# A change to a kernel

A Trainium2 kernel in raw Bass. Each change is traced through the code before it is run; then its result is given, and at the end why.

## The inputs

From the reference program:

~~~python
D_MODEL = 1024
BATCH = 1
SEQ = 256
DEPTH = 2
CHUNK = 64
N_MIXERS = 2
MIX_WIDTH = D_MODEL // 2
SGU_CHUNK = 128
SGU_HEADS = 4
SGU_HEAD_DIM = MIX_WIDTH // SGU_HEADS
CONV_WIDTH = 3
N_MEM = 256
XA_HEADS = 4
XA_HEAD_DIM = MIX_WIDTH // XA_HEADS
N_EXPERTS = 16
N_GROUPS = 4
GROUP_SIZE = N_EXPERTS // N_GROUPS
TOP_K = 2
D_EXPERT = D_MODEL // 2
N_A = (DEPTH + 1) // 2
N_B = DEPTH // 2
ALPHA = (2 * DEPTH) ** 0.25
BETA = (8 * DEPTH) ** -0.25
LN_EPS = 1e-5
H_A = 8
NOPE = 64
ROPE_D = 32
V_A = 64
Q_LORA = 256
KV_LORA = 128
W_A = H_A * V_A
H_B = 8
HD_B = 64
W_B = H_B * HD_B
H_C = 8
HD_C = 64
W_C = H_C * HD_C
DECAY_LORA = 64
AAA_LORA = 64
MV_LORA = 32
SHIFT_COLS = 3 * W_C + DECAY_LORA + AAA_LORA
ROPE_THETA = 10000.0
Q_BLOCK = 128
RWKV_DECAY_SCALE = 0.606531
GN_EPS = 64e-5
EPS = 1e-6
NEG_INF = -1e30
IN_SIZES = (Q_LORA, KV_LORA, ROPE_D, W_A,
            W_B, W_B, W_B, H_B, W_B,
            SHIFT_COLS, W_C,
            3 * D_MODEL)
IN_COLS = sum(IN_SIZES)
def setup_inputs(seed=0):
    out = dict(first_inputs(seed))
    for name, value in second_inputs(seed + 1).items():
        if name != "x":
            out[name + "_2"] = value
    return out
def setup_inputs(seed=0):
    import zlib
    import numpy as np
    out = dict(_drawn_inputs(seed))
    spreads = {}
    factors = {'sgu_ln_g': 3.352,
     'sgu_b': 2.82,
     'mla_qa_g_2': 8.0,
     'mla_kva_g_2': 8.0,
     'mla_q_g_2': 8.0,
     'mla_knope_g_2': 8.0,
     'mla_krope_g_2': 8.0,
     'fox_q_g_2': 8.0,
     'fox_k_g_2': 8.0,
     'rwkv_k_k_2': 4.502,
     'rwkv_lnx_g_2': 6.327,
     'rwkv_lnx_b_2': 6.379}
    for name, (base, spread) in spreads.items():
        noise = np.random.default_rng([zlib.crc32(name.encode()), seed]).standard_normal(out[name].shape)
        drawn = base * np.exp(spread * noise) if base else spread * noise
        out[name] = __import__('jax').numpy.asarray(drawn.astype(out[name].dtype))
    for name, factor in factors.items():
        out[name] = (out[name] * factor).astype(out[name].dtype)
    return out
~~~

## The kernel

This version passes the check below. Parts that the changes do not touch are left out, as marked.

~~~python
import concourse.bass as bass
from concourse import mybir
from contextlib import ExitStack
P = 128
T = 256
TT = T // P
D = 1024
KD = D // P
MIX = 512
KM = MIX // P
NHX = 4
XSCALE = P ** -0.5
NE, NG, GS = 16, 4, 4
F = 512
DEPTH = 2
ALPHA = (2 * DEPTH) ** 0.25
LN_EPS, RMS_EPS, GN_EPS = 1e-5, 1e-6, 64e-5
NH = 8
HC = 64
# ... lines 20 to 26 left out
NPAIR = NE // 2
SLOTS_OF = 64
HALF_SLOT = SLOT // 2
NSLOT = 15
NEARLY = 1
PAIR_UNITS = 12
UNITS = NPAIR * PAIR_UNITS
# ... lines 34 to 60 left out
NRAW = 4
NHIGH = 3
# ... lines 63 to 67 left out
C_ID, C_BLOCK, C_TRI, C_ONES, C_LEV = [P * n for n in range(5)]
# ... lines 69 to 90 left out
def two_blocks(nc, x0, x0T, memT0, sguT, wfirst0, wfirst1, wmoe, wsecond, lora, rw, consts, colp, rowa, lnrows, rows2, out):
# ... lines 92 to 95 left out
    MUL, ADD, SUB, MAX, MIN = ALU.mult, ALU.add, ALU.subtract, ALU.max, ALU.min
    ctx = ExitStack()
    with ctx:
        def sb(name, n):
            return ctx.enter_context(nc.sbuf_tensor(name, [P, n], f32))[:, :]
        semaphores = {}
        def sem(name):
            if name not in semaphores:
                semaphores[name] = ctx.enter_context(nc.semaphore(name))
            return semaphores[name]
        def v3(ap, a):
            return ap.rearrange("p (a b) -> p a b", a=a)
# ... lines 108 to 110 left out
        def reduced(name, at, *shape):
            n = 1
            for d in shape:
                n *= d
            ap = nc.alloc_sbuf_tensor_at(name, [P, n], f32r, offset=at)[:, :]
            return v3(ap, shape[0]) if len(shape) == 2 else ap
        ring_at = -(-nc.sbuf_base // 32) * 32
        ring = sb("ring", 7 * HALF_SLOT)
        low_at = -(-nc.sbuf_base // 32) * 32
        xT_raw = v3(sb("xT_raw", KD * T), KD)
# ... lines 121 to 126 stand in the diff
        y_nat = v3(wide[:, 0:TT * D], TT)
        xT_hi = reduced("xT_hi", wide_at + 4 * TT * D, KD, T)
        xT_lo = reduced("xT_lo", low_at, KD, T)
        apart_hi = reduced("apart_hi", wide_at + 4 * TT * D, HALF_SLOT)
        catT_lo = reduced("catT_lo", low_at, KD, T)
        rows_at = -(-nc.sbuf_base // 32) * 32
# ... lines 133 to 142 left out
        ARENA = 24112
        arena_at = -(-nc.sbuf_base // 32) * 32
        arena = sb("arena", ARENA)
        banks = [ctx.enter_context(nc.psum_tensor(f"bank{b}", [P, 512], f32)) for b in range(8)]
# ... lines 147 to 171 left out
        ident = mat(C_ID)
        def per_channel(ap, n):
            return bc(ap.unsqueeze(2), P, ap.shape[1], n)
# ... lines 175 to 177 left out
        S_MX, S_NM, S_SUM, S_RS = small[:, 92:108], small[:, 108:124], small[:, 124:140], small[:, 140:156]
        S_SC, S_COMB = small[:, 160:192], small[:, 192:224]
        S_CHOSEN, S_LATE = small[:, 224:256], small[:, 560:592]
        S_RANKS = small[:, 264:304]
        S_VALS = small[:, 640:680]
        S_GSC, S_SEL = S_VALS[:, 0:TT * NG], S_VALS[:, TT * NG:]
        S_GRANK, S_RANK = S_RANKS[:, 0:TT * NG], S_RANKS[:, TT * NG:]
# ... lines 185 to 190 stand in the diff
        S_TOLD = small[:, 604:606]
        c1 = Carve()
        memT_hi = reduced("memT_hi", arena_at, KD, T)
        c1.at += KD * T
        rowa_sb = c1(NROWA)
        mem_at = c1.at
# ... lines 197 to 210 left out
        memT_raw = c1(KD, T)
        memT_lo = reduced("memT_lo", arena_at + 4 * memT_at, KD, T)
        bgT = uT
        ce = Carve(base1)
        og_at = ce.at
# ... lines 216 to 221 stand in the diff
        tok_slots = [ce(HALF_SLOT) for n in range(2)]
        put = [reduced(f"put{b}", arena_at + 4 * (ce.at + b * T), T) for b in range(2)]
# ... lines 224 to 241 stand in the diff
                 ring[:, NRAW * HALF_SLOT:(NRAW + 1) * HALF_SLOT], ring[:, (NRAW + 1) * HALF_SLOT:(NRAW + 2) * HALF_SLOT],
                 wide[:, 0:HALF_SLOT], xT_raw.rearrange("p a b -> p (a b)"), wide[:, HALF_SLOT:SLOT],
                 y_moe.rearrange("p a b -> p (a b)")]
# ... lines 245 to 254 stand in the diff
        rlT, klT, vlT = sh[:, 0:4, :], sh[:, 4:8, :], sh[:, 8:12, :]
        norm_row = arena[:, mem_at:mem_at + D]
        assert mem_at + D <= base1 and mem_at + D <= c2.at
# ... lines 258 to 287 left out
        lw, aa, kk = (lw0, v3(rows[:, 0:MIX], 4)), (aa0, v3(rows[:, MIX:2 * MIX], 4)), (kk0, t1)
# ... lines 289 to 338 left out
        bank_free = [sem(f"bank_free{b}") for b in range(8)]
        dve_step, act_step = sem("dve_step"), sem("act_step")
        class Counts:
# ... lines 342 to 347 left out
            def sends(self, s):
                first = 1 if s in bank_free else 0
                self.sent[s.name] = self.sent.get(s.name, first) + 1
                self.last, self.value = s, self.sent[s.name]
                return 1
# ... lines 353 to 367 left out
            def used(self, b):
                return self.uses[b] + 1
# ... lines 370 to 377 left out
        def _(sp):
            n = 0
            def load(src, at):
                nonlocal n
                width = PIECES[n][0]
                if n >= NRAW:
# ... lines 384 to 390 stand in the diff
            sp.dma_start(memT_raw, memT0).then_inc(sem("memT_loaded"), 16)
            at = 0
            for i in range(DEPTH):
                for u in range(FIRST_PIECES[i] - (2 if i else 0)):
                    at = load((wfirst0, wfirst1)[i], at)
                    if n == 2:
                        sp.dma_start(xT_raw, x0T).then_inc(sem("xT_loaded"), 16)
                    if n == NRAW:
                        sp.dma_start(x_nat, x0).then_inc(sem("x_loaded"), 16)
                    if n == PIECE_AT["wo1a"]:
                        sp.wait_ge(sem("x_ready"), 2)
# ... lines 402 to 410 stand in the diff
                        sp.wait_ge(sem("attended"), i + 1)
                        if slot in (3, 4):
                            sp.wait_ge(sem("tok_ready"), i + 1)
                    elif slot in RAW_SLOT:
                        r = RAW_SLOT.index(slot)
                        sp.wait_ge(sem("piece_free"), n - (n - 1 - r) % NRAW)
# ... lines 417 to 430 left out
                    sp.wait_ge(sem("put_full"), 4 * NPAIR * (i + 1))
# ... lines 432 to 447 left out
        def _(pe_eng):
# ... lines 449 to 479 left out
            def carry(ins):
                if owed[0]:
                    owed[0] -= 1
                    ins.then_inc(sem("unit_free"), 1)
            def busy(b, n):
                pe_eng.wait_ge(bank_free[b], pe.used(b))
                for _ in range(n):
                    mm(banks[b][:, :], ident, cst[:, 0:4 * P])
# ... lines 488 to 586 left out
            for i in range(DEPTH):
# ... lines 588 to 603 left out
                if i == 0:
# ... lines 605 to 610 left out
                    for c in range(TT):
                        pe_eng.wait_ge(bank_free[c], pe.reuse(c))
                        bank = banks[c]
# ... lines 614 to 658 left out
                else:
                    parts = []
                    for tt in range(TT):
                        tok = slice(tt * P, (tt + 1) * P)
# ... lines 663 to 700 left out
                busy(4, 3)
                pe_eng.wait_ge(sem("chosen_ready"), pe.next("chosen_ready"))
                pe_eng.wait_ge(bank_free[0], pe.reuse(0))
                bank = banks[0]
                chosen = [S_CHOSEN[:, tt * NE:(tt + 1) * NE] for tt in range(TT)]
                mm(bank[:, 0:NE], mat(C_TRI), chosen[0])
# ... lines 707 to 769 stand in the diff
                        w = unit(p, u)
                        for kk in range(2):
# ... lines 772 to 786 stand in the diff
                def up(p):
                    if p:
                        pe_eng.wait_ge(sem("h_ready"), NPAIR * i + p)
                    hidden(p, 4, banks[4]).then_inc(sem("up_full"), 1)
                def turn(p):
# ... lines 792 to 801 stand in the diff
                    pe_eng.wait_ge(sem("hT_ready"), g + 1)
                    if p:
                        pe_eng.wait_ge(sem("og_second"), 2 * g)
                    if p == last:
                        keep(3)
                    for k in range(KM):
                        w = unit(p, 8 + k)
                        for n in range(2):
                            for m in range(2):
                                own = slice(64 * m, 64 * m + 64)
                                ins = nc.tensor.matmul(banks[(7, 3)[n]][own, :], hT[:, k, own], w[:, n, m, :], start=k == 0, stop=k == KM - 1)
                                if n == 0 and m == 0:
                                    carry(ins)
                            if k == KM - 1:
# ... lines 816 to 843 stand in the diff
                            at = (4 * half + k) * P
                            ins = nc.tensor.transpose(banks[b][:, k * P:(k + 1) * P], x_nat[:, tt, at:at + P], ident)
                        ins.then_inc(sem(kind + "turned"), 1)
                    pe_eng.wait_ge(sem(kind + "tokens_ready"), 4)
                    for p in range(NPAIR):
                        pe_eng.wait_ge(sem(kind + "loaded"), 16 * (PAIR_UNITS * p + 8))
                        for m in range(2):
                            for tt in range(TT):
                                q, tok = (2 * p + m) * TT + tt, slice(tt * P, (tt + 1) * P)
# ... lines 853 to 855 left out
                                    pe_eng.wait_ge(sem(kind + "hT_ready"), q)
# ... lines 857 to 866 left out
                        pe_eng.wait_ge(sem(kind + "hT_ready"), 2 * TT * (p + 1))
# ... lines 868 to 885 left out
            def scores(kdim, used):
                for h in range(NH):
# ... lines 888 to 892 left out
                    bank = banks[b]
# ... lines 894 to 924 left out
            def merge_values(name, split):
# ... lines 926 to 928 left out
                for n in range(2):
                    w = [v3(half, 4) for half in piece(name, n)]
                    for tt in range(TT):
                        b, tok = n + 2 * tt, slice(tt * P, (tt + 1) * P)
# ... lines 933 to 970 left out
            for l in range(DEPTH):
# ... lines 972 to 1103 left out
                for tt in range(TT):
# ... lines 1105 to 1162 left out
                    for h in range(NH):
                        par, j = h % 2, h // 2
                        ps, cols = slice(64 * par, 64 * par + 64), slice(j * HC, (j + 1) * HC)
# ... lines 1166 to 1198 left out
                    for j in range(4):
                        cols = slice(j * HC, (j + 1) * HC)
# ... lines 1201 to 1208 left out
                    for c in range(1 - tt, 2):
                        before = states[2 * tt + c - 1]
                        for j in range(4):
                            cols = slice(j * HC, (j + 1) * HC)
# ... lines 1213 to 1227 left out
        def _(act_eng):
# ... lines 1229 to 1246 left out
            def high_to(name, more=2):
                end = min(PIECE_AT[name] + more, last_piece)
                while act.pieces < end:
# ... lines 1250 to 1255 left out
                    act_eng.wait_ge(sem(f"piece_raw{u % NRAW}"), 16 * (u // NRAW + 1))
                    if split == APART:
                        act_eng.wait_ge(sem("piece_free"), PIECE_AT["xt"] + 2)
                    elif h >= NHIGH:
# ... lines 1260 to 1266 stand in the diff
            def tok_high(i):
                act_eng.wait_ge(sem("tok_product"), i + 1)
                nc.scalar.activation(catT_hi[:, 4 * i:4 * i + 4, :], uT, ACT.Copy).then_inc(sem("tok_high"), 1)
            act_eng.wait_ge(sem("memT_loaded"), 16)
            nc.scalar.activation(memT_hi, memT_raw, ACT.Copy).then_inc(sem("memT_high"), 1)
            for i in range(DEPTH):
# ... lines 1273 to 1342 left out
                    roots(2)
                if i + 1 < DEPTH:
# ... lines 1345 to 1364 stand in the diff
                    act_eng.wait_ge(sem("gate_full"), g + 1)
# ... lines 1366 to 1376 stand in the diff
                        high_to(("q1", "lat.0")[i], 1 + i)
                    for half, b in enumerate((7, 3)):
                        act_eng.wait_ge(sem(("down_first", "down_second")[half]), g + 1)
                        nc.scalar.activation(og_hi[:, half * 512:(half + 1) * 512], banks[b][:, :], ACT.Copy).then_inc(sem("og_first"), 1)
                act_eng.wait_ge(sem("spill_known"), i + 1)
                spilt = act_eng.value_load(spill_info[0:1, 0:1], min_val=0, max_val=NE)
                with act_eng.If(spilt > 0):
                    kind = f"spill{i}_"
# ... lines 1385 to 1397 left out
                        nc.scalar.activation(hT_spill[:, q % (2 * TT), :, :], v3(banks[7][:, :], KM), ACT.Copy).then_inc(sem(kind + "hT_ready"), 1)
# ... lines 1399 to 1440 left out
            def y_high(l, tt):
                tok = slice(tt * P, (tt + 1) * P)
# ... lines 1443 to 1615 left out
        def _(dve_eng):
# ... lines 1617 to 1695 left out
            for i in range(DEPTH):
# ... lines 1697 to 1720 left out
                for h in range(NHX):
                    dve_eng.wait_ge(sem("exp_done"), dve.next("exp_done"))
                    v.reciprocal(S_RS[:, 2 * h:2 * h + 2], S_SUM[:, 2 * h:2 * h + 2]).then_inc(dve_step, dve.sends(dve_step))
                    dve_eng.wait_ge(dve.last, dve.value)
                    v.tensor_tensor(xsc[:, h, :, :], xsc[:, h, :, :], per_channel(S_RS[:, 2 * h:2 * h + 2], T), MUL).then_inc(sem("p_ready"), dve.sends(sem("p_ready")))
                low_to(later)
# ... lines 1727 to 1732 stand in the diff
                    low_to("kvv0")
                    dve_eng.wait_ge(sem("gelu_done"), dve.next("gelu_done"))
# ... lines 1735 to 1791 left out
                else:
                    for tt in range(TT):
# ... lines 1794 to 1804 left out
                        v.scalar_tensor_tensor(y_nat[:, tt, :], y_nat[:, tt, :], S_MV[:, 2 * tt:2 * tt + 1], rows[:, 0:D], SUB, MUL).then_inc(dve_step, dve.sends(dve_step))
                        root_at(tt)
# ... lines 1807 to 1812 stand in the diff
                v.tensor_copy(S_SC, banks[1][:, 0:TT * NE]).then_inc(bank_free[1], dve.sends(bank_free[1]))
                dve_eng.wait_ge(dve.last, dve.value)
                pairs = v3(S_BIG[:, 0:48], TT * NG)
                v.tensor_tensor(pairs[:, :, 0:3], sel4[:, :, 1:4], bc(sel4[:, :, 0:1], P, TT * NG, 3), ADD).then_inc(dve_step, dve.sends(dve_step))
                v.tensor_tensor(pairs[:, :, 3:5], sel4[:, :, 2:4], bc(sel4[:, :, 1:2], P, TT * NG, 2), ADD).then_inc(dve_step, dve.sends(dve_step))
                v.tensor_tensor(pairs[:, :, 5:6], sel4[:, :, 3:4], sel4[:, :, 2:3], ADD).then_inc(dve_step, dve.sends(dve_step))
# ... lines 1819 to 1821 left out
                def ranks(vals, a, dst):
                    other = bc(vals.unsqueeze(2), P, a, GS, GS)
                    own = bc(vals.unsqueeze(3), P, a, GS, GS)
# ... lines 1825 to 1845 left out
                v.reciprocal(S_RS[:, 0:TT], S_RS[:, 0:TT]).then_inc(dve_step, dve.sends(dve_step))
                dve_eng.wait_ge(bank_full[0], dve.next(("full", 0)))
                v.tensor_tensor(S_KEY, banks[0][:, 0:TT * NE], S_CHOSEN, MUL).then_inc(dve_step, dve.sends(dve_step))
                v.tensor_scalar(S_CNT, banks[0][:, TT * NE:TT * NE + NE], SLOTS_OF + 0.5, None, ALU.is_gt).then_inc(bank_free[0], dve.sends(bank_free[0]))
                dve_eng.wait_ge(dve.last, dve.value)
                def picks(first, last):
# ... lines 1852 to 1895 stand in the diff
                    for half, b in enumerate((7, 3)):
                        dve_eng.wait_ge(sem("og_first"), 2 * g + half + 1)
                        cols = slice(half * 512, (half + 1) * 512)
                        v.tensor_tensor(og_lo[:, cols], banks[b][:, :], og_hi[:, cols], SUB).then_inc(sem("og_second"), 1)
                dve_eng.wait_ge(sem("spill_known"), i + 1)
# ... lines 1901 to 1910 stand in the diff
                        at = q % TT * NE + q // TT
                        v.scalar_tensor_tensor(hh, banks[4][:, :], S_LATE[:, at:at + 1], hh, MUL, MUL).then_inc(sem(kind + "h_ready"), 1)
                    dve_eng.wait_ge(sem(kind + "pair_done"), NPAIR)
# ... lines 1914 to 1916 left out
                        dve_eng.wait_ge(sem("put_full"), 4 * (NPAIR * (i + 1) - 1) + 2 * n + tt + 1)
# ... lines 1918 to 1990 left out
            def shift(l, first, tiles, dcol=dcol):
# ... lines 1992 to 1994 left out
                for m in range(tiles):
                    mu = 12 + l * CP_LAYER + first + m
                    ins = v.scalar_tensor_tensor(sh[:, first + m, :], dcol[:, m, :], col[:, mu:mu + 1], pcol[:, m, 1:T + 1], MUL, ADD)
# ... lines 1998 to 2004 left out
            def softmax(scales, between=None):
                for half in range(2):
                    for h in range(4 * half, 4 * half + 4):
# ... lines 2008 to 2012 left out
                        for tt, cols in ((0, slice(0, P)), (1, slice(P, 3 * P))):
                            ins = v.scalar_tensor_tensor(Pm[:, h, cols], banks[b][:, cols], scales[:, tt * NH + h:tt * NH + h + 1],
# ... lines 2015 to 2490 left out
    for at, f in ((C_COS, np.cos), (C_SIN, np.sin)):
# ... lines 2492 to 2495 left out
    own, other = np.arange(GS)[:, None], np.arange(GS)[None, :]
# ... lines 2497 to 2519 left out
    first = [cat([across(w_kv[0][:, 0:512]), across(w_in[0][:, 1024:1536]), across(w_in[0][:, 0:512]), tiles(w_in[0][:, 512:1024]),
                  tiles(w_kv[0][:, 512:1024]), across(w_kv[1][:, 0:512])] + w_o[0] + [tiles(w_kv[1][:, 512:1024])]),
             cat([across(w_in[1][:, 1536:2048])] + [across(w_in[1][:, n:n + 512]) for n in (0, 512, 1024)] + [w_o[1][n][:, lo:lo + HALF_SLOT] for lo in (HALF_SLOT, 0) for n in range(2)])]
# ... lines 2523 to 2528 left out
    at = np.cumsum([0, LAT, MIX, MIX, MIX, MIX, NH, MIX, MIX, MIX, MIX, 128, MIX])
    c_lat, c_ga, c_fq, c_fk, c_fv, c_ff, c_gb, c_r, c_k, c_v, c_wa, c_gc, c_mg = at
    second, lora, cols, rows2 = [], [], [], []
# ... lines 2532 to 2554 left out
    tokens = a["x"][0]
# ... lines 2556 to 2572 left out
~~~

## The check

Each version is built for the chip and then run in the instruction-level simulator with its race detector on. The run must end, and the outputs must be finite and agree with the reference within bounds. A version can fail by a data race, a semaphore race, a deadlock, NaN or inf, wrong values, a read of memory that it has not written, or a refusal by the build. The simulator fills memory that was never written with NaN and refuses most reads of bytes that still belong to an earlier tile.

## Change 1, to the kernel above

~~~diff
--- before.py
+++ after.py
@@ -121,6 +121,7 @@
         assert low_at == ring_at + 4 * 7 * HALF_SLOT
         cst = sb("cst", NCONST)
         col = sb("col", NCOLP)
+        x_nat_at = -(-nc.sbuf_base // 32) * 32
         x_nat = v3(sb("x_nat", TT * D), TT)
         wide_at = -(-nc.sbuf_base // 32) * 32
         wide = sb("wide", SLOT)
@@ -185,6 +186,9 @@
         S_BIG, S_BIG2 = small[:, 304:432], small[:, 432:560]
         S_KEY, S_CG, S_CNT = small[:, 680:712], small[:, 712:720], small[:, 720:736]
         S_TURN = small[0:NE, 304:560]
+        ident_r = ctx.enter_context(nc.sbuf_tensor("ident_r", [P, P], f32r))[:, :]
+        comb_hi = ctx.enter_context(nc.sbuf_tensor("comb_hi", [P, TT * NE], f32r))[:, :]
+        comb_lo = ctx.enter_context(nc.sbuf_tensor("comb_lo", [P, TT * NE], f32r))[:, :]
         spill_info = ctx.enter_context(nc.sbuf_tensor("spill_info", [P, 2], mybir.dt.int32))[:, :]
         S_POOL = small[:, 608:610]
         S_MARK = small[:, 600:604]
@@ -216,6 +220,7 @@
         og_hi = reduced("og_hi", arena_at + 4 * og_at, D)
         og_lo = reduced("og_lo", arena_at + 4 * (og_at + D), D)
         ce.at += 2 * D
+        pick_at = ce.at
         pick = ce(TT, NE * SLOTS_OF)
         assert ce.at <= vv_at
         ce = Carve(vv_at)
@@ -224,18 +229,27 @@
         ce.at += 2 * T
         assert ce.at <= xsc_at
         ce = Carve()
-        now = ce(KD, P)
+        now = ce(KD, 2 * P)
+        assert ce.at <= KD * T
+        scratch = arena[:, 0:2 * 40 * GS]
         hh = ce(F)
         hT = ce(KM, P)
-        assert ce.at <= KD * T
+        last_chunk_at = ce.at
+        assert last_chunk_at + 512 <= mem_at - NE
         ce = Carve(memT_at)
         y_moe = ce(TT, D)
-        scratch = ce(2 * 40 * GS)
         far_at = ARENA - HALF_SLOT
-        assert ce.at <= far_at
+        x_chunks = []
+        for c in range(2 * TT):
+            at = ce.at + 512 * c if c < 3 else last_chunk_at
+            assert c == 3 or at + 512 <= far_at
+            x_chunks.append(reduced(f"x_hi{c}", arena_at + 4 * at, 512))
+        x_lo = reduced("x_lo", x_nat_at, TT, D)
+        pick_r = reduced("pick_r", arena_at + 4 * pick_at, TT, NE * SLOTS_OF)
         xT_spill = v3(arena[:, og_at:og_at + KD * T], KD)
         hT_spill = v4(arena[:, og_at + KD * T:og_at + 2 * KD * T], 4, KM)
         LAST_PUT = (0, 1, 2, 6)
+        TURN_BANK = (0, 6)
         slots = [arena[:, far_at:far_at + HALF_SLOT], arena[:, xsc_at:xsc_at + HALF_SLOT], arena[:, xsc_at + HALF_SLOT:memT_at],
                  tok_slots[0], tok_slots[1],
                  ring[:, (NRAW + 2) * HALF_SLOT:(NRAW + 3) * HALF_SLOT], raw[2], raw[3], raw[0], raw[1],
@@ -245,10 +259,11 @@
         RAW_SLOT, HIGH_SLOT = (8, 9, 6, 7), (10, 11, 5)
         EARLY, NORMED, TOKENS = (0, 1, 2, 3, 4), 12, (13, 14)
         SPILL_SLOTS = EARLY + (NORMED,) + TOKENS
-        SLOT_OF = list(range(NSLOT + NEARLY)) + [(u - NEARLY) % NSLOT for u in range(NSLOT + NEARLY, UNITS)]
-        LOADS = [SLOT_OF.count(slot) for slot in range(NSLOT + NEARLY)]
-        LOAD_NO = [SLOT_OF[:u].count(SLOT_OF[u]) + 1 for u in range(UNITS)]
-        LAST_USE = [max(u for u in range(UNITS) if SLOT_OF[u] == slot) for slot in range(NSLOT + NEARLY)]
+        FILLED = ((0, 1, 2, 3, 4, 6, 7, 10, 8, 11, 9, 5, 12, 13, 14), tuple(range(NSLOT)))
+        SLOT_OF = [list(order) + [NSLOT] + [order[(u - NEARLY) % NSLOT] for u in range(NSLOT + NEARLY, UNITS)] for order in FILLED]
+        LOADS = [SLOT_OF[0].count(slot) for slot in range(NSLOT + NEARLY)]
+        LOAD_NO = [[of[:u].count(of[u]) + 1 for u in range(UNITS)] for of in SLOT_OF]
+        LAST_USE = [[max(u for u in range(UNITS) if of[u] == slot) for slot in range(NSLOT + NEARLY)] for of in SLOT_OF]
         c2 = Carve()
         gates = c2(2, 4, T)
         sh = c2(13, T)
@@ -384,7 +399,7 @@
                     sp.wait_ge(sem("piece_free"), n - NRAW + 1)
                 for i in range(DEPTH):
                     if 0 <= n - sum(FIRST_PIECES[0:i + 1]) < NRAW:
-                        sp.wait_ge(sem("unit_free"), UNITS * i + LAST_USE[RAW_SLOT[n % NRAW]] + 1)
+                        sp.wait_ge(sem("unit_free"), UNITS * i + LAST_USE[i][RAW_SLOT[n % NRAW]] + 1)
                 sp.dma_start(raw[n % NRAW][:, 0:width], src[:, at:at + width]).then_inc(sem(f"piece_raw{n % NRAW}"), 16)
                 n += 1
                 return at + width
@@ -402,9 +417,9 @@
                         for slot in (0, NSLOT):
                             sp.dma_start(slots[slot], wmoe[i, slot, :, :]).then_inc(sem(f"unit_full{slot}"), 16)
                 for u in range(UNITS):
-                    slot = SLOT_OF[u]
+                    slot = SLOT_OF[i][u]
                     if u >= NSLOT + NEARLY:
-                        sp.wait_ge(sem("unit_free"), UNITS * i + max(w for w in range(u) if SLOT_OF[w] == slot) + 1)
+                        sp.wait_ge(sem("unit_free"), UNITS * i + max(w for w in range(u) if SLOT_OF[i][w] == slot) + 1)
                     elif i and slot in (0, NSLOT):
                         continue
                     elif slot in EARLY:
@@ -707,63 +722,72 @@
                 for at, second in ((NE, C_TRI), (2 * NE, C_ONES)):
                     mm(bank[:, at:at + NE], mat(C_ONES), chosen[0], stop=False)
                     mm(bank[:, at:at + NE], mat(second), chosen[1], start=False, full=0 if at > NE else None)
-                def gather(p, half):
+                taken = 4 * (NPAIR - 1) * i
+                def gather(p, n):
+                    d, pairs = NPAIR // 2 * i + p // 2, slice(p * P, (p + 2) * P)
+                    b = (0, 1, 3, 7)[n] if p == 0 else n % 2
+                    if p == 0 and n == 0:
+                        busy(4, 1)
+                        pe_eng.wait_ge(sem("routed"), 3 * i + 1)
+                        for other in range(8):
+                            pe_eng.wait_ge(bank_free[other], pe.used(other))
+                    elif p and n == 0:
+                        pe_eng.wait_ge(sem("routed"), 3 * i + 3)
+                        pe_eng.wait_ge(sem("put_taken"), taken + 4 * (p - 1))
+                    elif p and n > 1:
+                        pe_eng.wait_ge(sem(("tokens_first", "tokens_second")[n - 2]), 2 * d + 1)
+                    for kk in range(2):
+                        k, o = 2 * n + kk, banks[b][:, kk * 2 * P:(kk + 1) * 2 * P]
+                        cols = slice(k % 4 * P, (k % 4 + 1) * P)
+                        for tt in range(TT):
+                            ins = nc.tensor.matmul(o, x_chunks[2 * tt + k // 4][:, cols], pick_r[:, tt, pairs], start=tt == 0, stop=False)
+                            if kk == 0 and tt == 0:
+                                carry(ins)
+                            ins = nc.tensor.matmul(o, x_lo[:, tt, k * P:(k + 1) * P], pick_r[:, tt, pairs], start=False, stop=tt == 1)
+                    ins.then_inc(sem("gather_full"), 1)
+                def turn_picks(p):
                     g, pair = NPAIR * i + p, slice(p * P, (p + 1) * P)
-                    if half == 0:
-                        if p == 0:
-                            busy(4, 1)
-                            pe_eng.wait_ge(sem("slots_ready"), i + 1)
-                            for b in range(8):
-                                pe_eng.wait_ge(bank_free[b], pe.used(b))
-                        else:
-                            pe_eng.wait_ge(sem("picks_ready"), i + 1)
-                            pe_eng.wait_ge(sem("tokens_first"), g)
-                            pe_eng.wait_ge(sem("tokens_second"), g)
-                        if p > 1:
-                            pe_eng.wait_ge(sem("put_taken"), 4 * (NPAIR - 1) * i + 4 * (p - 1))
-                    for k4 in range(4):
-                        k, o = 4 * half + k4, banks[half][:, k4 * P:(k4 + 1) * P]
-                        for tt in range(TT):
-                            ins = nc.tensor.matmul(o, x_nat[:, tt, k * P:(k + 1) * P], pick[:, tt, pair], start=tt == 0, stop=tt == 1)
-                            if k4 == 0 and tt == 0:
-                                carry(ins)
-                    ins.then_inc(sem("gather_full"), 1)
-                    if half == 0:
-                        return
                     if p == 0:
-                        pe_eng.wait_ge(sem("comb_ready"), i + 1)
+                        pe_eng.wait_ge(sem("routed"), 3 * i + 2)
                     else:
+                        pe_eng.wait_ge(sem("routed"), 3 * i + 3)
                         pe_eng.wait_ge(sem("put_ready"), g)
                         pe_eng.wait_ge(sem("sums_ready"), 2 * g)
+                        if p > 1:
+                            pe_eng.wait_ge(sem("put_taken"), taken + 4 * (p - 2) + 2)
                     for tt in range(TT):
                         four = tt * NE + p // 2 * GS
-                        nc.tensor.matmul(banks[2][:, T:T + GS], pick[:, tt, pair], S_COMB[:, four:four + GS], start=tt == 0, stop=tt == 1)
+                        ins = nc.tensor.matmul(banks[2][:, T:T + GS], pick_r[:, tt, pair], comb_hi[:, four:four + GS], start=tt == 0, stop=False)
+                        if tt == 0:
+                            carry(ins)
+                        nc.tensor.matmul(banks[2][:, T:T + GS], pick_r[:, tt, pair], comb_lo[:, four:four + GS], start=False, stop=tt == 1)
                     for tt in range(TT):
-                        ins = nc.tensor.transpose(banks[2][:, tt * P:(tt + 1) * P], pick[:, tt, pair], ident)
-                    ins.then_inc(sem("gather_full"), 1)
-                def put_pair(p, kept=False):
+                        ins = nc.tensor.matmul(banks[2][:, tt * P:(tt + 1) * P], pick_r[:, tt, pair], ident_r, start=True, stop=True)
+                    ins.then_inc(sem("comb_full"), 1)
+                def put_half(p, half, kept=False):
                     g = NPAIR * i + p
                     if not kept:
                         pe_eng.wait_ge(sem("put_ready"), g + 2)
                         pe_eng.wait_ge(sem("sums_ready"), 2 * (g + 2))
-                    for half in range(2):
-                        pe_eng.wait_ge(sem("og_first"), 2 * g + half + 1)
-                        cols = slice(half * 512, (half + 1) * 512)
-                        for n in (half, half + 2):
-                            tok = slice(n // 2 * P, (n // 2 + 1) * P)
-                            ins = nc.tensor.matmul(banks[LAST_PUT[n]][:, :], put[p % 2][:, tok], og_hi[:, cols], start=not kept, stop=False)
-                            carry(ins)
-                        pe_eng.wait_ge(sem("og_second"), 2 * g + half + 1)
-                        for n in (half, half + 2):
-                            tok = slice(n // 2 * P, (n // 2 + 1) * P)
-                            nc.tensor.matmul(banks[LAST_PUT[n]][:, :], put[p % 2][:, tok], og_lo[:, cols],
-                                             start=False, stop=True).then_inc(sem("put_full"), 1)
+                        if p:
+                            pe_eng.wait_ge(sem("put_taken"), taken + 4 * p)
+                    pe_eng.wait_ge(sem("og_first"), 2 * g + half + 1)
+                    cols = slice(half * 512, (half + 1) * 512)
+                    for n in (half, half + 2):
+                        tok = slice(n // 2 * P, (n // 2 + 1) * P)
+                        ins = nc.tensor.matmul(banks[LAST_PUT[n]][:, :], put[p % 2][:, tok], og_hi[:, cols], start=not kept, stop=False)
+                        carry(ins)
+                    pe_eng.wait_ge(sem("og_second"), 2 * g + half + 1)
+                    for n in (half, half + 2):
+                        tok = slice(n // 2 * P, (n // 2 + 1) * P)
+                        nc.tensor.matmul(banks[LAST_PUT[n]][:, :], put[p % 2][:, tok], og_lo[:, cols],
+                                         start=False, stop=True).then_inc(sem("put_full"), 1)
                 def keep(n):
                     carry(nc.tensor.matmul(banks[LAST_PUT[n]][:, :], ident, y_moe[:, n // 2, (n % 2) * 512:(n % 2 + 1) * 512], start=True, stop=False))
                 def unit(p, u):
                     u += PAIR_UNITS * p
-                    slot = SLOT_OF[u]
-                    pe_eng.wait_ge(sem(f"unit_full{slot}"), 16 * (LOADS[slot] * i + LOAD_NO[u]))
+                    slot = SLOT_OF[i][u]
+                    pe_eng.wait_ge(sem(f"unit_full{slot}"), 16 * (LOADS[slot] * i + LOAD_NO[i][u]))
                     return v4(slots[slot], 2, 2)
                 def hidden(p, first, bank):
                     for u in range(first, first + 4):
@@ -772,15 +796,16 @@
                             k = 2 * (u - first) + kk
                             for m in range(2):
                                 own = slice(64 * m, 64 * m + 64)
-                                ins = nc.tensor.matmul(bank[own, :], now[:, k, own], w[:, kk, m, :], start=k == 0, stop=k == KD - 1)
+                                ins = nc.tensor.matmul(bank[own, :], now[:, k, p % 2 * P + 64 * m:p % 2 * P + 64 * m + 64], w[:, kk, m, :],
+                                                       start=k == 0, stop=k == KD - 1)
                                 if kk == 0 and m == 0:
                                     carry(ins)
                         owed[0] += 1
                     return ins
                 def gate(p):
                     g = NPAIR * i + p
-                    pe_eng.wait_ge(sem("tokens_first"), g + 1)
-                    pe_eng.wait_ge(sem("tokens_second"), g + 1)
+                    pe_eng.wait_ge(sem("tokens_first"), 2 * (g // 2) + 2)
+                    pe_eng.wait_ge(sem("tokens_second"), 2 * (g // 2) + 2)
                     if p:
                         pe_eng.wait_ge(sem("silu_done"), g)
                     hidden(p, 0, banks[5]).then_inc(sem("gate_full"), 1)
@@ -792,10 +817,10 @@
                     g = NPAIR * i + p
                     if p:
                         pe_eng.wait_ge(sem("hT_ready"), g)
-                        pe_eng.wait_ge(sem("put_taken"), 4 * (NPAIR - 1) * i + 4 * p)
+                        pe_eng.wait_ge(sem("put_taken"), taken + (4 * p if p % 2 else 4 * (p - 1) + 2))
                     pe_eng.wait_ge(sem("h_ready"), g + 1)
                     for k in range(KM):
-                        ins = nc.tensor.transpose(banks[6][:, k * P:(k + 1) * P], hh[:, k * P:(k + 1) * P], ident)
+                        ins = nc.tensor.transpose(banks[TURN_BANK[p % 2]][:, k * P:(k + 1) * P], hh[:, k * P:(k + 1) * P], ident)
                     ins.then_inc(sem("hT_full"), 1)
                 def down(p):
                     g = NPAIR * i + p
@@ -816,28 +841,42 @@
                                 ins.then_inc(sem(("down_first", "down_second")[n]), 1)
                         owed[0] += 1
                 last = NPAIR - 1
-                gather(0, 0)
-                gather(0, 1)
+                for n in range(4):
+                    gather(0, n)
+                turn_picks(0)
                 for p in range(NPAIR):
                     gate(p)
                     if p:
-                        put_pair(p - 1)
+                        put_half(p - 1, 0)
+                    if p % 2:
+                        put_half(p - 1, 1)
                     up(p)
-                    if p < last:
+                    if p % 2 == 0:
+                        if p:
+                            put_half(p - 1, 1)
+                        else:
+                            turn_picks(1)
+                    elif p < last:
                         gather(p + 1, 0)
+                        gather(p + 1, 1)
                     else:
-                        pe_eng.wait_ge(sem("put_taken"), 4 * (NPAIR - 1) * (i + 1))
+                        pe_eng.wait_ge(sem("put_taken"), taken + 4 * last)
                         for n in range(3):
                             keep(n)
                     turn(p)
-                    if p < last:
-                        gather(p + 1, 1)
+                    if p % 2 and p < last:
+                        gather(p + 1, 2)
+                        gather(p + 1, 3)
+                    if p and p < last:
+                        turn_picks(p + 1)
                     down(p)
-                put_pair(last, True)
+                for half in range(2):
+                    put_half(last, half, True)
                 pe_eng.wait_ge(sem("spill_known"), i + 1)
                 spilt = pe_eng.value_load(spill_info[0:1, 0:1], min_val=0, max_val=NE)
                 with pe_eng.If(spilt > 0):
                     kind = f"spill{i}_"
+                    pe_eng.wait_ge(sem(kind + "places"), 4)
                     for g, b in enumerate((3, 4, 5, 7)):
                         tt, half = g // 2, g % 2
                         for k in range(4):
@@ -1260,7 +1299,7 @@
                         act_eng.wait_ge(sem("piece_free"), HIGH_USER[h - NHIGH] + 1)
                     for n in range(DEPTH):
                         if split == 1 and 0 <= h - HIGHS[sum(FIRST_PIECES[0:n + 1])] < NHIGH:
-                            act_eng.wait_ge(sem("unit_free"), UNITS * n + LAST_USE[HIGH_SLOT[h % NHIGH]] + 1)
+                            act_eng.wait_ge(sem("unit_free"), UNITS * n + LAST_USE[n][HIGH_SLOT[h % NHIGH]] + 1)
                     nc.scalar.activation(high_of(u)[:, 0:width], raw[u % NRAW][:, 0:width], ACT.Copy).then_inc(sem("piece_high"), 1)
             def two_tiles(dst, b, m, func=ACT.Copy):
                 copy_out(dst[:, 2 * m:2 * m + 2, :], b, v3(banks[b][:, :], 2), func)
@@ -1345,20 +1384,23 @@
                     for tt, b in ((0, 7), (1, 5)):
                         copy_out(vmem[:, tt, :], b, banks[b][:, :])
                 turned_x()
+                for c in range(2 * TT):
+                    nc.scalar.activation(x_chunks[c], x_nat[:, c // 2, c % 2 * 512:(c % 2 + 1) * 512], ACT.Copy).then_inc(sem("x_high"), 1)
                 act_eng.wait_ge(bank_full[5], act.next(("full", 5)))
                 nc.scalar.activation(S_TURN, banks[5][0:NE, 0:T], ACT.Sigmoid).then_inc(bank_free[5], act.sends(bank_free[5]))
                 act_eng.wait_ge(act.last, act.value)
                 nc.scalar.activation(S_MARK[0:NE, 1:2], S_TURN[:, 0:1], ACT.Copy).then_inc(sem("scores_ready"), act.sends(sem("scores_ready")))
                 nc.scalar.activation(S_MARK[:, 2:3], S_MARK[:, 0:1], ACT.Silu).then_inc(act_step, act.sends(act_step))
-                def tokens(p):
-                    g = NPAIR * i + p
-                    act_eng.wait_ge(sem("gather_full"), 3 * g + 1)
-                    nc.scalar.activation(now[:, 0:4, :], v3(banks[0][:, :], 4), ACT.Copy).then_inc(sem("tokens_first"), 1)
+                def tokens(p, n):
+                    d, b = NPAIR // 2 * i + p // 2, (0, 1, 3, 7)[n] if p == 0 else n % 2
+                    act_eng.wait_ge(sem("gather_full"), 4 * d + n + 1)
+                    nc.scalar.activation(now[:, 2 * n:2 * n + 2, :], v3(banks[b][:, :], 2), ACT.Copy).then_inc(sem("tokens_first"), 1)
                 def turned_comb(p):
                     g = NPAIR * i + p
-                    act_eng.wait_ge(sem("gather_full"), 3 * g + 3)
+                    act_eng.wait_ge(sem("comb_full"), g + 1)
                     nc.scalar.activation(put[p % 2], banks[2][:, 0:T], ACT.Copy).then_inc(sem("put_ready"), 1)
-                tokens(0)
+                tokens(0, 0)
+                tokens(0, 2)
                 turned_comb(0)
                 for p in range(NPAIR):
                     g = NPAIR * i + p
@@ -1366,11 +1408,16 @@
                     if p:
                         act_eng.wait_ge(sem("h_ready"), g)
                     nc.scalar.activation(hh, banks[5][:, :], ACT.Silu).then_inc(sem("silu_done"), 1)
-                    if p + 1 < NPAIR:
-                        tokens(p + 1)
+                    if p == 0:
+                        turned_comb(1)
+                    renewed = p % 2 and p + 1 < NPAIR
+                    if renewed:
+                        tokens(p + 1, 0)
                     act_eng.wait_ge(sem("hT_full"), g + 1)
-                    nc.scalar.activation(hT, v3(banks[6][:, :], KM), ACT.Copy).then_inc(sem("hT_ready"), 1)
-                    if p + 1 < NPAIR:
+                    nc.scalar.activation(hT, v3(banks[TURN_BANK[p % 2]][:, :], KM), ACT.Copy).then_inc(sem("hT_ready"), 1)
+                    if renewed:
+                        tokens(p + 1, 2)
+                    if p and p + 1 < NPAIR:
                         turned_comb(p + 1)
                     if p == NPAIR - 1:
                         last_piece += 2
@@ -1727,6 +1774,7 @@
                 if i == 0:
                     dve_eng.wait_ge(sem("cst_loaded"), 16)
                     dve_eng.wait_ge(sem("par_loaded"), 64)
+                    v.tensor_copy(ident_r, ident).then_inc(dve_step, dve.sends(dve_step))
                     v.tensor_tensor(S_BIG, mat(C_TRI), mat(C_BLOCK), MAX).then_inc(dve_step, dve.sends(dve_step))
                     dve_eng.wait_ge(dve.last, dve.value)
                     v.tensor_tensor(sgw, sgw, bc(S_BIG.unsqueeze(1), P, 4, P), MUL).then_inc(sem("sgu_w_ready"), dve.sends(sem("sgu_w_ready")))
@@ -1807,6 +1855,10 @@
                         ready = sem(("x_first", "x_ready")[tt])
                         v.scalar_tensor_tensor(x_nat[:, tt, :], y_nat[:, tt, :], S_RSTD[:, tt:tt + 1], rows[:, D:2 * D], MUL, ADD).then_inc(ready, dve.sends(ready))
                 turned_x()
+                for c in range(2 * TT):
+                    at = slice(c % 2 * 512, (c % 2 + 1) * 512)
+                    dve_eng.wait_ge(sem("x_high"), 2 * TT * i + c + 1)
+                    v.tensor_tensor(x_lo[:, c // 2, at], x_nat[:, c // 2, at], x_chunks[c], SUB).then_inc(dve_step, dve.sends(dve_step))
                 dve_eng.wait_ge(bank_full[1], dve.next(("full", 1)))
                 sel4 = v3(S_SEL, TT * NG)
                 v.tensor_tensor(v3(S_SEL, TT), v3(banks[1][:, 0:TT * NE], TT), per_column(rowa_sb[:, R_RB:R_RB + NE], TT), ADD).then_inc(dve_step, dve.sends(dve_step))
@@ -1852,44 +1904,63 @@
                     n = last - first
                     places = bc(cst[:, C_IOTA:C_IOTA + SLOTS_OF].unsqueeze(1), P, n, SLOTS_OF)
                     for tt in range(TT):
-                        ins = v.tensor_tensor(v3(pick[:, tt, first * SLOTS_OF:last * SLOTS_OF], n), places,
+                        ins = v.tensor_tensor(v3(pick_r[:, tt, first * SLOTS_OF:last * SLOTS_OF], n), places,
                                               per_channel(S_KEY[:, tt * NE + first:tt * NE + last], SLOTS_OF), ALU.is_equal)
                     return ins
-                picks(0, 2).then_inc(sem("slots_ready"), dve.sends(sem("slots_ready")))
-                v.tensor_tensor(v3(S_COMB, TT), v3(S_COMB, TT), per_channel(S_RS[:, 0:TT], NE), MUL).then_inc(sem("comb_ready"), dve.sends(sem("comb_ready")))
-                picks(2, NE).then_inc(sem("picks_ready"), dve.sends(sem("picks_ready")))
+                picks(0, 4).then_inc(sem("routed"), dve.sends(sem("routed")))
+                v.tensor_tensor(v3(S_COMB, TT), v3(S_COMB, TT), per_channel(S_RS[:, 0:TT], NE), MUL).then_inc(dve_step, dve.sends(dve_step))
+                dve_eng.wait_ge(dve.last, dve.value)
+                v.tensor_copy(comb_hi, S_COMB).then_inc(dve_step, dve.sends(dve_step))
+                dve_eng.wait_ge(dve.last, dve.value)
+                v.tensor_tensor(comb_lo, S_COMB, comb_hi, SUB).then_inc(sem("routed"), dve.sends(sem("routed")))
+                picks(4, NE).then_inc(sem("routed"), dve.sends(sem("routed")))
                 v.tensor_reduce(S_MX[:, 0:1], S_CNT, AX, ADD).then_inc(dve_step, dve.sends(dve_step))
                 dve_eng.wait_ge(dve.last, dve.value)
                 v.tensor_copy(spill_info[:, 0:1], S_MX[:, 0:1]).then_inc(sem("spill_known"), dve.sends(sem("spill_known")))
-                def tokens(p):
-                    g = NPAIR * i + p
-                    dve_eng.wait_ge(sem("gather_full"), 3 * g + 2)
-                    v.tensor_copy(now[:, 4:8, :], v3(banks[1][:, :], 4)).then_inc(sem("tokens_second"), 1)
-                    dve_eng.wait_ge(sem("put_ready"), g + 1)
+                def tokens(p, n):
+                    d, b = NPAIR // 2 * i + p // 2, (0, 1, 3, 7)[n] if p == 0 else n % 2
+                    dve_eng.wait_ge(sem("gather_full"), 4 * d + n + 1)
+                    v.tensor_copy(now[:, 2 * n:2 * n + 2, :], v3(banks[b][:, :], 2)).then_inc(sem("tokens_second"), 1)
+                def sums(p):
+                    dve_eng.wait_ge(sem("put_ready"), NPAIR * i + p + 1)
                     for m in range(2):
                         own, at = slice(64 * m, 64 * m + 64), T + 2 * (p % 2) + m
                         v.tensor_copy(S_CG[own, p:p + 1], banks[2][own, at:at + 1]).then_inc(sem("sums_ready"), 1)
-                tokens(0)
+                def add_put(p, half):
+                    g = NPAIR * i + p
+                    for n in (half, half + 2):
+                        at, cols = 2 * half + n // 2, slice(half * 512, (half + 1) * 512)
+                        dve_eng.wait_ge(sem("put_full"), 4 * g + at + 1)
+                        o, bank = y_moe[:, n // 2, cols], banks[LAST_PUT[n]]
+                        if p == 0:
+                            v.scalar_tensor_tensor(o, x_lo[:, n // 2, cols], ALPHA, bank[:, :], MUL, ADD).then_inc(sem("put_taken"), 1)
+                            dve_eng.wait_ge(sem("put_taken"), 4 * (NPAIR - 1) * i + at + 1)
+                            v.scalar_tensor_tensor(o, x_chunks[2 * (n // 2) + half], ALPHA, o, MUL, ADD).then_inc(dve_step, dve.sends(dve_step))
+                        else:
+                            if p == 1:
+                                dve_eng.wait_ge(dve_step, dve.sent[dve_step.name])
+                            dve_eng.wait_ge(sem("put_taken"), 4 * (NPAIR - 1) * i + 4 * p)
+                            v.tensor_tensor(o, o, bank[:, :], ADD).then_inc(sem("put_taken"), 1)
+                tokens(0, 1)
+                tokens(0, 3)
+                sums(0)
                 for p in range(NPAIR):
                     g = NPAIR * i + p
                     if p:
-                        for at, n in enumerate((0, 2, 1, 3)):
-                            half = slice((n % 2) * 512, (n % 2 + 1) * 512)
-                            dve_eng.wait_ge(sem("put_full"), 4 * (g - 1) + at + 1)
-                            o, bank = y_moe[:, n // 2, half], banks[LAST_PUT[n]]
-                            if p == 1:
-                                ins = v.scalar_tensor_tensor(o, x_nat[:, n // 2, half], ALPHA, bank[:, :], MUL, ADD)
-                            else:
-                                if at == 0:
-                                    dve_eng.wait_ge(sem("put_taken"), 4 * (NPAIR - 1) * i + 4 * (p - 1))
-                                ins = v.tensor_tensor(o, o, bank[:, :], ADD)
-                            ins.then_inc(sem("put_taken"), 1)
+                        add_put(p - 1, 0)
+                    if p % 2:
+                        add_put(p - 1, 1)
                     dve_eng.wait_ge(sem("up_full"), g + 1)
                     dve_eng.wait_ge(sem("silu_done"), g + 1)
                     dve_eng.wait_ge(sem("sums_ready"), 2 * (g + 1))
                     v.scalar_tensor_tensor(hh, banks[4][:, :], S_CG[:, p:p + 1], hh, MUL, MUL).then_inc(sem("h_ready"), 1)
+                    if p and p % 2 == 0:
+                        add_put(p - 1, 1)
+                    if p % 2 and p + 1 < NPAIR:
+                        tokens(p + 1, 1)
+                        tokens(p + 1, 3)
                     if p + 1 < NPAIR:
-                        tokens(p + 1)
+                        sums(p + 1)
                     if p == NPAIR - 1:
                         last_piece += 2
                         low_to(("q1", "lat.0")[i], 1 + i)
@@ -1901,10 +1972,13 @@
                 spilt = dve_eng.value_load(spill_info[0:1, 0:1], min_val=0, max_val=NE)
                 with dve_eng.If(spilt > 0):
                     kind = f"spill{i}_"
+                    for c in range(2 * TT):
+                        at = slice(c % 2 * 512, (c % 2 + 1) * 512)
+                        v.tensor_tensor(x_nat[:, c // 2, at], x_chunks[c], x_lo[:, c // 2, at], ADD).then_inc(sem(kind + "places"), 1)
                     v.tensor_scalar(S_LATE, S_KEY, SLOTS_OF + 0.5, None, ALU.is_gt).then_inc(sem(kind + "places"), 1)
-                    dve_eng.wait_ge(sem(kind + "places"), 1)
+                    dve_eng.wait_ge(sem(kind + "places"), 5)
                     v.tensor_tensor(S_LATE, S_LATE, S_COMB, MUL).then_inc(sem(kind + "places"), 1)
-                    dve_eng.wait_ge(sem(kind + "places"), 2)
+                    dve_eng.wait_ge(sem(kind + "places"), 6)
                     for q in range(2 * NPAIR * TT):
                         dve_eng.wait_ge(sem(kind + "up_full"), q + 1)
                         dve_eng.wait_ge(sem(kind + "silu_done"), q + 1)
~~~

### Trace

1. Hunks in order.
- 121: records `x_nat_at`.
- 185: new f32r tensors `ident_r`, `comb_hi`, `comb_lo`.
- 216: records `pick_at`.
- 224: `now` doubles to [8, 256]; `scratch` moves to arena 0..320; f32r `x_chunks[0..3]`, `x_lo` (over `x_nat`), `pick_r` (over `pick`); `TURN_BANK = (0, 6)`.
- 245, 384, 402, 1260: slot tables per layer.
- 707 to 843, PE: `gather(p, n)` for two pairs at once, `turn_picks`, `put_half`, new order; semaphores `routed`, `comb_full`; spill wait `places >= 4`.
- 1345, 1366, ACT: `x_chunks` copies (`x_high`), `tokens(p, n)`, early `turned_comb(1)`.
- 1727, 1807, 1852, 1901, DVE: `ident_r`, `x_lo`, picks, comb split, `sums`, `add_put`, spill rebuild of `x_nat`.

2. Layout. `now` takes 2048 = KD*T floats, `hh` 2048..2560, `hT` 2560..3072, `x_chunks[3]` 3072..3584, asserted below `mem_at - NE`. NROWA, `memT_at` and the place of R_RB in `rowa_sb` (which starts at 2048) are left out, so the asserts cannot be summed. New SBUF is 512 + 128 + 128 bytes per partition; the total cannot be formed. `scratch` is now under `now`; its users are left out.

3. Slots. `FILLED[0]` holds each of 0..14 once, so the position u maps by `(u-1) % 15` as before. Units 16..95 number 80 = 5*15 + 5, with positions 0..4 taking the extra load. Both orders have slots 0..4 there, so `LOADS` from `SLOT_OF[0]` holds for layer 1. `SLOT_OF[1][0] = 0` and `[15] = NSLOT` match the early loads. The raw-slot wait on `piece_free` only moves earlier in SP's stream.

4. Gather counts. 4 gathers of 4 parts per layer; d = 4i + p//2. ACT `tokens(p,0)` waits `4d+1`, `(p,2)` `4d+3`; DVE `4d+2`, `4d+4`. Each of `tokens_first`, `tokens_second` rises 2 per d; `gate` waits `2*(g//2)+2`: 2 for g = 0, 1; 4 for g = 2; 16 for g = 15. For p = 2, n = 2 reuses bank 0 after `tokens_first >= 2d+1 = 3`; n = 3 reuses bank 1 after `tokens_second >= 3`.

5. Bank 0 across an odd trip, p = 1. `put_half(0,0)` writes banks 0, 2; `put_half(0,1)` banks 1, 6. `gather(2,0)` waits `put_taken >= 4*(2-1) = 4`, all four DVE reads. `turn(1)` writes bank 6 after `put_taken >= 4`. Does `put_half(0,0)` overwrite bank 0 while ACT copies turn(0) out of it? `down(0)` waits `hT_ready >= 1` earlier on PE, which closes it.

6. Even trip, p = 2. `put_half(1,0)` waits `put_ready >= 3`, `sums_ready >= 6`, `put_taken >= 4`; `gate(2)` has already seen tokens 4/4, so banks 0, 1 are drained. `put_full` order is half 0 (n = 0, 2) then half 1, matching `4g + at + 1` with at = 0, 1, 2, 3. `turn(2)` into bank 0 waits `4*1+2 = 6`, the reads of banks 0, 2. `turn_picks(3)` into bank 2 waits `4*1+2`, and turn(2) already holds 6. For `turn_picks(2)` the wait is 2, `turn_picks(4)`: needs bank 2 of put(2), count 10, waits `4*2+2 = 10`. `turn_picks(3)` needs put(1) half 0, count 6, waits 6. These agree.

7. Bank 6 at p = 2: `put_half(1,1)` writes banks 1, 6 after `up(2)`; bank 6 held turn(1), read before `hT_ready >= 2`, which `down(1)` waited for. At p = 3 `put_half(2,0)` waits `put_taken >= 8`, covering `add_put(1,1)`.

8. Cycles? p = 1: PE `put_half(0,·)` needs `put_ready >= 2` (ACT `turned_comb(1)` in trip 0, after `comb_full 2`, issued after `up(0)`) and `sums(1)`, issued by DVE after the trip-0 product. ACT's `turned_comb(1)` precedes its `hT_full` wait; PE issues `turn_picks(1)` before `turn(0)`, needing `put_ready 1`, `sums_ready 2`, `routed 3`, all free of turn(0). DVE trip 2: `add_put(1,0)`, product, `add_put(1,1)`; PE's `put_half(1,1)` needs `og_second 4`, sent at the end of DVE trip 1. Last trip: `keep` waits 28, reached by `add_put(6,1)` at the start of trip 7. Every wait is met.

9. `put[p%2]`: `turned_comb(p+1)` overwrites `put[(p-1)%2]`; `comb_full` for p+1 comes from a matmul after both `put_half(p-1,·)`. The Trainium skill, "TensorE: Matmul & The Clock Gate", says matmuls start and end in program order. Likewise `tokens(p+1,n)` rewrites `now` only after `gather_full`, which follows `up(p)`.

10. Banks 3, 7 in `gather(0,2..3)`: all `bank_free` waits precede; `down(0)` writes them after `gate(0)` saw both token counts at 2.

11. Bank 2 accumulation. The comb group runs `start` at tt 0 hi, three adds, and ends before the two `ident_r` matmuls. The Trainium skill, "PSUM — Partial Sum Buffer", says a first matmul clears bits, not data, so columns 256..260 survive. Gather groups kk = 0, 1 share a bank one after the other. `pick` entries are 0 or 1, so `pick_r.T @ ident_r` is the transpose.

12. `x_lo` written in place over `x_nat`. Does an earlier reader of `x_nat` remain? ACT's copy of chunk c is closed by `x_high >= 4i + c + 1`; chunk c touches only its own 512 columns. PE transposes behind `turned_x()` and the waits inside it are left out. ACT's and DVE's new instructions both stand after their own `turned_x()`.

13. DVE same-queue reads. `add_put(0,half)`: second op waits `put_taken >= at+1`. `add_put(1,0)` waits `dve_step` at its full count, which includes the four second ops. Those `dve_step` increments come after earlier increments; `comb_lo` waits `dve.last`. `x_lo` writes increment `dve_step` and a later `dve.last` wait precedes `picks(0,4)`, whose `routed 1` releases PE.

14. `routed`: three per layer; 1 gives experts 0..3 = columns 0..256, which `gather(0)` reads; 2 gives combs; 3 the rest.

15. Spill. The rebuild increments `places` 4 times, then 5, 6. PE waits `>= 4`, an intermediate value of one engine's queue; PE reads `x_nat` only. The rebuild reads `x_chunks` and `x_lo`, still intact unless the last-trip pieces reach them; lines left out. Later writes of `x_nat` in the passing form follow the last put.

16. Dtypes. f32r is written by ACT and DVE and fed to PE, as `og_hi`, `og_lo`, `put` are; each matmul pairs two f32r operands, and `pick_r` and `x_lo` are written under those names before any read. Four-column f32r output writes all 128 partitions.

17. Weighing. No printed line yields a certain fault. The riskiest new access is the in-place `x_lo` write, closed against ACT by `dve_eng.wait_ge(sem("x_high"), 2 * TT * i + c + 1)`, then bank 0 reuse in `gather(p,0)`, closed by `put_taken >= taken + 4*(p-1)`. Residual risk lies in the unseen overlaps of `x_chunks`, `scratch` and `hh`, and the layout asserts. The forecast is a pass.

Verdict before the run: it passes the check (chance of passing: 57 in 100).

### Result

The version passed the check. It also gave the right result on a Trainium2 chip.

## Why change 1 passed

A near version was stopped at a read of bytes that conflict with another tensor:

~~~text
RuntimeError: Attempt to read data for sbuf tensor arena (id: 28) accessed memory that's potentially conflicting with
  - pick_r_74 (line 115, 
~~~

From that version to this one (the hunks that bear on the fault; 3 others are left out):

~~~diff
--- before.py
+++ after.py
@@ -187,4 +187,7 @@
         S_KEY, S_CG, S_CNT = small[:, 680:712], small[:, 712:720], small[:, 720:736]
         S_TURN = small[0:NE, 304:560]
+        ident_r = ctx.enter_context(nc.sbuf_tensor("ident_r", [P, P], f32r))[:, :]
+        comb_hi = ctx.enter_context(nc.sbuf_tensor("comb_hi", [P, TT * NE], f32r))[:, :]
+        comb_lo = ctx.enter_context(nc.sbuf_tensor("comb_lo", [P, TT * NE], f32r))[:, :]
         spill_info = ctx.enter_context(nc.sbuf_tensor("spill_info", [P, 2], mybir.dt.int32))[:, :]
         S_POOL = small[:, 608:610]
@@ -241,5 +244,5 @@
             at = ce.at + 512 * c if c < 3 else last_chunk_at
             assert c == 3 or at + 512 <= far_at
-            x_chunks.append((arena[:, at:at + 512], reduced(f"x_hi{c}", arena_at + 4 * at, 512)))
+            x_chunks.append(reduced(f"x_hi{c}", arena_at + 4 * at, 512))
         x_lo = reduced("x_lo", x_nat_at, TT, D)
         pick_r = reduced("pick_r", arena_at + 4 * pick_at, TT, NE * SLOTS_OF)
@@ -755,9 +758,10 @@
                     for tt in range(TT):
                         four = tt * NE + p // 2 * GS
-                        ins = nc.tensor.matmul(banks[2][:, T:T + GS], pick[:, tt, pair], S_COMB[:, four:four + GS], start=tt == 0, stop=tt == 1)
+                        ins = nc.tensor.matmul(banks[2][:, T:T + GS], pick_r[:, tt, pair], comb_hi[:, four:four + GS], start=tt == 0, stop=False)
                         if tt == 0:
                             carry(ins)
+                        nc.tensor.matmul(banks[2][:, T:T + GS], pick_r[:, tt, pair], comb_lo[:, four:four + GS], start=False, stop=tt == 1)
                     for tt in range(TT):
-                        ins = nc.tensor.transpose(banks[2][:, tt * P:(tt + 1) * P], pick[:, tt, pair], ident)
+                        ins = nc.tensor.matmul(banks[2][:, tt * P:(tt + 1) * P], pick_r[:, tt, pair], ident_r, start=True, stop=True)
                     ins.then_inc(sem("comb_full"), 1)
                 def put_half(p, half, kept=False):
@@ -1771,4 +1775,5 @@
                     dve_eng.wait_ge(sem("cst_loaded"), 16)
                     dve_eng.wait_ge(sem("par_loaded"), 64)
+                    v.tensor_copy(ident_r, ident).then_inc(dve_step, dve.sends(dve_step))
                     v.tensor_tensor(S_BIG, mat(C_TRI), mat(C_BLOCK), MAX).then_inc(dve_step, dve.sends(dve_step))
                     dve_eng.wait_ge(dve.last, dve.value)
@@ -1904,5 +1909,9 @@
                     return ins
                 picks(0, 4).then_inc(sem("routed"), dve.sends(sem("routed")))
-                v.tensor_tensor(v3(S_COMB, TT), v3(S_COMB, TT), per_channel(S_RS[:, 0:TT], NE), MUL).then_inc(sem("routed"), dve.sends(sem("routed")))
+                v.tensor_tensor(v3(S_COMB, TT), v3(S_COMB, TT), per_channel(S_RS[:, 0:TT], NE), MUL).then_inc(dve_step, dve.sends(dve_step))
+                dve_eng.wait_ge(dve.last, dve.value)
+                v.tensor_copy(comb_hi, S_COMB).then_inc(dve_step, dve.sends(dve_step))
+                dve_eng.wait_ge(dve.last, dve.value)
+                v.tensor_tensor(comb_lo, S_COMB, comb_hi, SUB).then_inc(sem("routed"), dve.sends(sem("routed")))
                 picks(4, NE).then_inc(sem("routed"), dve.sends(sem("routed")))
                 v.tensor_reduce(S_MX[:, 0:1], S_CNT, AX, ADD).then_inc(dve_step, dve.sends(dve_step))
@@ -1927,5 +1936,5 @@
                             v.scalar_tensor_tensor(o, x_lo[:, n // 2, cols], ALPHA, bank[:, :], MUL, ADD).then_inc(sem("put_taken"), 1)
                             dve_eng.wait_ge(sem("put_taken"), 4 * (NPAIR - 1) * i + at + 1)
-                            v.scalar_tensor_tensor(o, x_chunks[n][0], ALPHA, o, MUL, ADD).then_inc(dve_step, dve.sends(dve_step))
+                            v.scalar_tensor_tensor(o, x_chunks[2 * (n // 2) + half], ALPHA, o, MUL, ADD).then_inc(dve_step, dve.sends(dve_step))
                         else:
                             if p == 1:
@@ -1966,5 +1975,5 @@
                     for c in range(2 * TT):
                         at = slice(c % 2 * 512, (c % 2 + 1) * 512)
-                        v.tensor_tensor(x_nat[:, c // 2, at], x_chunks[c][0], x_lo[:, c // 2, at], ADD).then_inc(sem(kind + "places"), 1)
+                        v.tensor_tensor(x_nat[:, c // 2, at], x_chunks[c], x_lo[:, c // 2, at], ADD).then_inc(sem(kind + "places"), 1)
                     v.tensor_scalar(S_LATE, S_KEY, SLOTS_OF + 0.5, None, ALU.is_gt).then_inc(sem(kind + "places"), 1)
                     dve_eng.wait_ge(sem(kind + "places"), 5)
~~~

The weakest place is the aliasing: `pick_r` lies over `pick` at `pick_at` in `arena`, and `picks` writes those bytes as `pick_r`. The rule comes from the check and the message: the simulator refuses most reads of bytes under one tensor while they belong to another. In the near version `turn_picks` still read `pick[:, tt, pair]`, a view of `arena`, in the comb matmul and in the transpose. That fits "read data for sbuf tensor arena ... conflicting with pick_r_74". The message does not name the instruction; the comb matmul is likely, as it is issued first. The lines of `gather` in the near version are not printed; it likely read `pick_r` already.

This version reads `pick_r[:, tt, pair]` in all three matmuls of `turn_picks`. Their partners are f32r too: `comb_hi` and `comb_lo` for the weights, `ident_r` in place of `transpose`. DVE writes `comb_hi`, waits on `dve.last`, then writes `comb_lo`, which raises `routed` to `3 * i + 2`, the value `turn_picks(0)` waits for.

The near version also read `x_chunks[n][0]`, an `arena` view, of bytes that ACT presumably wrote as `x_chunks[c][1]` (that line is not printed); that would likely be refused the same way (not run). This version keeps one name per chunk. In the passing kernel before the change, `pick` was written and read under one name.

The trace in hindsight. One clause of step 3 is false: the raw-slot waits do not only move earlier. In layer 0 slots 6 and 7 move from units 6 and 7 to units 5 and 6 and slot 8 stays at unit 8, but slot 9 moves from unit 9 to unit 10. The run passed all the same. Step 16 decided it: "`pick_r` and `x_lo` are written under those names before any read", with step 11 showing that `pick_r.T @ ident_r` replaces the transpose. Step 17 ranked the in-place `x_lo` write first and did not name the `pick`/`pick_r` aliasing, which is what the near version broke. Steps 2, 12 and 15 rested on left-out lines: the layout asserts, the users of `scratch`, the waits in `turned_x()`, the last-trip pieces. The result settles the asserts and the overlaps of `scratch`, `hh` and `x_chunks` on the path that ran. Whether the spill branch ran is not shown, so step 15 stays open.

To carry over. When a change places a second tensor (here an f32r alias from `reduced`) over existing bytes and moves the writer to the new name, list every later reader of those bytes and check that each uses the name that wrote them.
